# A change to a kernel

A Trainium2 kernel in Tile. Each change is traced through the code before it is run; then its result is given, and at the end why.

## The inputs

From the reference program:

~~~python
D_MODEL = 1024
BATCH = 1
SEQ = 512
DEPTH = 2
N_BRANCH = 4
MIX_W = D_MODEL // N_BRANCH
HEAD_DIM = 64
CONV_A_K = 31
NA_HEADS = MIX_W // HEAD_DIM
NA_ROWS = 8
NA_COLS = 16
GRID_W = 64
DIL_HEADS = MIX_W // HEAD_DIM
DIL_PAIRS = ((128, 1), (512, 4), (2048, 16))
SWA_Q_HEADS = MIX_W // HEAD_DIM
SWA_KV_HEADS = SWA_Q_HEADS // 2
SWA_WINDOW = 128
Q_BLOCK = 128
ROPE_THETA = 500000.0
ROPE_DIMS = HEAD_DIM // 4
D_FF = 2816
FFN_CONV_K = 3
EPS = 1e-6
NEG_INF = -1e30
IN_SIZES = (
    N_BRANCH * D_MODEL,
    2 * MIX_W,
    3 * NA_HEADS * HEAD_DIM,
    3 * DIL_HEADS * HEAD_DIM,
    SWA_Q_HEADS * HEAD_DIM,
    2 * SWA_KV_HEADS * HEAD_DIM,
)
N_IN = sum(IN_SIZES)
IN_SPLITS = [int(s) for s in np.cumsum(IN_SIZES)[:-1]]
kernel_name = 'hybrid_gated_parallel_encoder'
_drawn_inputs = setup_inputs
def setup_inputs(seed: int = 0) -> dict:
    key = jax.random.key(seed)
    ks = jax.random.split(key, 24)
    f32 = jnp.float32
    def nrm(k, shape, scale):
        return jax.random.normal(k, shape, f32) * scale
    def gain(k, shape):
        return 1.0 + 0.02 * jax.random.normal(k, shape, f32)
    return {
        'x': nrm(ks[0], (BATCH, SEQ, D_MODEL), 1.0),
        'g_mix': gain(ks[1], (DEPTH, D_MODEL)),
        'w_in': nrm(ks[2], (DEPTH, D_MODEL, N_IN), D_MODEL ** -0.5),
        'gate_b': nrm(ks[3], (DEPTH, N_BRANCH, D_MODEL), 0.01),
        'a_conv_w': nrm(ks[4], (DEPTH, CONV_A_K, MIX_W), CONV_A_K ** -0.5),
        'a_conv_b': nrm(ks[5], (DEPTH, MIX_W), 0.01),
        'a_ln_g': gain(ks[6], (DEPTH, MIX_W)),
        'a_ln_b': nrm(ks[7], (DEPTH, MIX_W), 0.01),
        'na_qn': gain(ks[8], (DEPTH, HEAD_DIM)),
        'na_kn': gain(ks[9], (DEPTH, HEAD_DIM)),
        'na_rpb': nrm(ks[10], (DEPTH, NA_HEADS, 2 * NA_ROWS - 1, 2 * NA_COLS - 1), 0.1),
        'dil_qn': gain(ks[11], (DEPTH, HEAD_DIM)),
        'dil_kn': gain(ks[12], (DEPTH, HEAD_DIM)),
        'swa_qn': gain(ks[13], (DEPTH, HEAD_DIM)),
        'swa_kn': gain(ks[14], (DEPTH, HEAD_DIM)),
        'swa_sink': nrm(ks[15], (DEPTH, SWA_Q_HEADS), 1.0),
        'w_branch': nrm(ks[16], (DEPTH, N_BRANCH, MIX_W, D_MODEL), MIX_W ** -0.5),
        'w_out': nrm(ks[17], (DEPTH, D_MODEL, D_MODEL), D_MODEL ** -0.5),
        'g_ffn': gain(ks[18], (DEPTH, D_MODEL)),
        'w_up': nrm(ks[19], (DEPTH, D_MODEL, 2 * D_FF), D_MODEL ** -0.5),
        'ffn_conv_w': nrm(ks[20], (DEPTH, FFN_CONV_K, 2 * D_FF), FFN_CONV_K ** -0.5),
        'ffn_conv_b': nrm(ks[21], (DEPTH, 2 * D_FF), 0.01),
        'w_down': nrm(ks[22], (DEPTH, D_FF, D_MODEL), D_FF ** -0.5),
    }
def setup_inputs(seed=0):
    import zlib
    import numpy as np
    out = dict(_drawn_inputs(seed))
    spreads = {}
    factors = {'g_mix': 4.214,
     'gate_b': 8.0,
     'a_conv_b': 5.786,
     'a_ln_g': 4.534,
     'a_ln_b': 8.0,
     'na_qn': 8.0,
     'na_kn': 8.0,
     'na_rpb': 5.194,
     'dil_qn': 8.0,
     'dil_kn': 8.0,
     'swa_qn': 8.0,
     'swa_kn': 8.0,
     'swa_sink': 8.0,
     'g_ffn': 2.801,
     'ffn_conv_b': 5.59}
    for name, (base, spread) in spreads.items():
        noise = np.random.default_rng([zlib.crc32(name.encode()), seed]).standard_normal(out[name].shape)
        drawn = base * np.exp(spread * noise) if base else spread * noise
        out[name] = __import__('jax').numpy.asarray(drawn.astype(out[name].dtype))
    for name, factor in factors.items():
        out[name] = (out[name] * factor).astype(out[name].dtype)
    return out
~~~

## The kernel

This version passes the check below. Parts that the changes do not touch are left out, as marked.

~~~python
from contextlib import ExitStack
from itertools import chain
import numpy as np
import concourse.bass as bass
from concourse import mybir
F32 = mybir.dt.float32
F32R = mybir.dt.float32r
I32 = mybir.dt.int32
AF = mybir.ActivationFunctionType
ALU = mybir.AluOpType
AX = mybir.AxisListType
PSUM = bass.MemoryType.PSUM
P = 128
L = 2
D = 1024
S = 512
KT = D // P
NB = S // P
DFF = 2816
NF = DFF // P
NP2 = 8
NK = NF - 2 * NP2
EPS = 1e-6
BIG = 1e30
EB = 4
LAG = 3
FIRST = 4000
_PAR = {}
_npar = 0
# ... lines 30 to 33 left out
NPAR = _npar
C_ID, C_ONE, C_COS, C_SIN, C_DIL, C_SWA = 0, 128, 136, 200, 264, 1160
NCST = 1544
NRES = C_DIL
WARM = 18
PHASE = 24
ORDER = (1, 2, 3, 0)
COL_A, COL_NA, COL_DIL, COL_SWA = 4096, 4608, 5376, 6144
def weight_units():
# ... lines 43 to 55 left out
    for d in range(8):
        units.append(('out', d, 1024))
    for i in range(NF):
        units.append(('up', i * P, 1024))
        units.append(('up', DFF + i * P, 1024))
    units.extend(('rows', (k0, h), 1024) for h in range(2) for k0 in range(0, NK, 2))
    units.extend(('quad', NK + 2 * j, 2048) for j in range(NP2))
    return units
UNITS = weight_units()
WLEN = sum(u[2] for u in UNITS) * P
def pack_weights(w_in, w_branch, w_out, w_up, w_down):
    out = np.empty((L, WLEN), np.float32)
    for l in range(L):
        off = 0
        for kind, a, n in UNITS:
# ... lines 71 to 87 left out
            dst.reshape(src.shape)[...] = src
    return out
def pack_params(i):
    out = np.empty((L, P, NPAR), np.float32)
    def put(l, name, arr):
        out[l, :, _PAR[name]:_PAR[name] + arr.shape[1]] = arr
    for l in range(L):
# ... lines 95 to 104 left out
        for name in ('na_qn', 'na_kn', 'dil_qn', 'dil_kn', 'swa_qn', 'swa_kn'):
            g = i[name][l]
            if not name.startswith('na'):
                rope.append(g[:16])
                g = np.concatenate([np.ones(16, np.float32), g[16:]])
# ... lines 110 to 112 left out
        put(l, 'sink', np.broadcast_to(i['swa_sink'][l], (P, 4)))
    return out
def na_tables(rpb):
    c_of = np.arange(S) // 8
    r_of = np.arange(S) % 8
    parts = []
    pad = np.concatenate([rpb.reshape(L, 4, -1), np.full((L, 4, 1), -BIG, np.float32)], -1)
    for blk, k0, k1 in ((1, 64, 320), (0, 0, 256), (3, 256, 512)):
        q = blk * P + np.arange(P)
        k = np.arange(k0, k1)
        cq, rq, ck, rk = c_of[q][:, None], r_of[q][:, None], c_of[k][None], r_of[k][None]
        cs = np.clip(cq - 8, 0, 48)
        ok = (ck >= cs) & (ck < cs + 16)
        idx = np.where(ok, (rk - rq + 7) * 31 + np.where(ok, ck - cq + 15, 0), 15 * 31)
        parts.append(pad[:, :, idx])
    return np.ascontiguousarray(np.concatenate(parts, -1), np.float32)
def constants():
    c = np.zeros((P, NCST), np.float32)
    c[:, C_ID:C_ID + P] = np.eye(P)
    c[:, C_ONE:C_ONE + 8] = 1.0
    p = np.arange(P)[:, None]
    d = np.arange(896)[None] - p - 384
    cnt = (np.abs(d) <= 64).astype(int) + ((d % 4 == 0) & (np.abs(d) <= 256)) + (d % 16 == 0)
    c[:, C_DIL:C_DIL + 896] = np.where(cnt > 0, np.log(np.maximum(cnt, 1)), -BIG)
    d = np.arange(384)[None] - P - p
    c[:, C_SWA:C_SWA + 384] = np.where(np.abs(d) <= 128, 0.0, -BIG)
    inv = np.power(500000.0, -(np.arange(0, 16, 2) / 16.0)).astype(np.float32)
    ang = (np.arange(S, dtype=np.float32)[:, None] * inv[None]).astype(np.float32).astype(np.float64)
    cos, sin = np.cos(ang), np.sin(ang)
    c[:, C_COS:C_COS + 64] = np.concatenate([cos, cos], 1).reshape(NB, P, 16).transpose(1, 0, 2).reshape(P, 64)
    c[:, C_SIN:C_SIN + 64] = np.concatenate([sin, -sin], 1).reshape(NB, P, 16).transpose(1, 0, 2).reshape(P, 64)
    return c
class Trunk:
    LOOK = 2
    def __init__(self, nc, tc, X0, xT, W, PAR, TB, CST, out):
        self.nc, self.tc = nc, tc
        self.X0, self.xT, self.W, self.PAR, self.TB, self.CST, self.out = X0, xT, W, PAR, TB, CST, out
    def weights(self, upto, ahead=3000, parts=1, queue=None):
        nc = self.nc
        while self.w_emitted < min(upto, len(self.w_list)):
            n, pieces = self.w_list[self.w_emitted]
            with self.tc.high_priority(offset=ahead):
                if n == 0:
                    n = 1024
                    raw = self.fp.tile([P, 1024], F32, name="w_raw", tag="w_more", bufs=2)
                else:
                    raw = self.wpool.tile([P, 1024], F32, name="w_raw", tag="w_raw", bufs=2)
                hi = self.wpool.tile([P, 1024], F32R, name="w_hi", tag="w_hi", bufs=3)
                lo = self.wpool.tile([P, 1024], F32R, name="w_lo", tag="w_lo", bufs=3)
# ... lines 162 to 176 left out
    def unit(self):
        self.weights(self.w_used + self.LOOK)
        self.w_used += 1
        return self.w_ready.pop(0)
    def mm(self):
        return self.psum.tile([P, 512], F32, name="mm", tag="mm", bufs=4)
    def aux(self):
        return self.psum.tile([P, 512], F32, name="aux", tag="aux", bufs=4)
    def prod(self, ps, wh, wl, xh, xl, start, stop):
        mm = self.nc.tensor.matmul
        mm(ps, lhsT=wh, rhs=xh, start=start, stop=False)
        mm(ps, lhsT=wh, rhs=xl, start=False, stop=False)
        self.last_mm = mm(ps, lhsT=wl, rhs=xh, start=False, stop=stop)
    def after_mm(self, ins):
        info = mybir.DependencyInfo(mybir.DependencyClass.NoSync, mybir.DependencyReason.SCHED_ONLY)
        self.tc.add_manual_dep(ins.ins, self.last_mm.ins.name, info, reason="pace")
    def first(self):
        return self.tc.high_priority(offset=FIRST)
    def block(self, ps):
        hi, lo = self.unit()
        for k in range(KT):
            s = slice(k * P, (k + 1) * P)
            self.prod(ps, hi[:, s], lo[:, s], self.Xh[k], self.Xl[k], k == 0, k == KT - 1)
            if k == KT // 2 - 1:
                self.tick()
    def rsqrt(self, pool, x, shape, y):
        v = self.nc.vector
        ii = pool.tile(shape, I32, name="rs_i", tag="rs_i", bufs=2)
        q = pool.tile(shape, F32, name="rs_q", tag="rs_q", bufs=2)
        v.tensor_single_scalar(ii, x.bitcast(I32), 1, ALU.logical_shift_right)
        v.tensor_scalar(y.bitcast(I32), ii, -1.0, float(0x5f3759df), ALU.mult, ALU.add)
        for _ in range(3):
            v.scalar_tensor_tensor(q, y, -0.5, y, ALU.mult, ALU.mult)
            v.tensor_tensor(q, q, x, ALU.mult)
            v.scalar_tensor_tensor(y, q, 1.5, y, ALU.add, ALU.mult)
    def par(self, name, i, rows=slice(None)):
        c = _PAR[name] + i
        return self.prm[rows, c:c + 1]
    def start_norm(self, g):
        self.gains = lambda d: self.par(g, d)
        self.sqacc = self.norm.tile([P, S + PHASE], F32, name="sqacc", tag="RB", bufs=1)[:, :S]
        self.Xh, self.Xl = [], []
    def norm_tile(self, d, xn, pool, lead=False):
        nc = self.nc
        g = self.gains(d)
        xh = self.xpool.tile([P, S], F32R, name=f"xh{d}", tag=f"xh{d}", bufs=1)
        xl = self.xpool.tile([P, S], F32R, name=f"xl{d}", tag=f"xl{d}", bufs=1)
# ... lines 224 to 234 left out
        else:
            sq = pool.tile([P, S], F32, name="sq", tag=self.sq_tag, bufs=2)
            nc.scalar.activation(sq, xn, AF.Square)
            nc.vector.tensor_tensor(self.sqacc, self.sqacc, sq, ALU.add)
    def finish_norm(self, delay, later=0, mid=0):
        nc = self.nc
        sqacc = self.sqacc
        self.rstd = self.norm.tile([P, NB], F32, name="rstd", tag="rstd", bufs=2)
        rstd = self.rstd
        def work():
# ... lines 245 to 250 left out
            with self.first():
                v = self.norm.tile([P, NB], F32, name="ms", tag="ms", bufs=2)
                nc.vector.tensor_scalar(v, ps[:, 0:NB], 1.0 / D, EPS, ALU.mult, ALU.add)
                self.rsqrt(self.norm, v, [P, NB], rstd)
            row = self.dram.tile([S], F32, name="row", tag="row", bufs=2)
# ... lines 256 to 262 left out
            self.RB = self.norm.tile([P, S + PHASE], F32, name="RB", tag="RB", bufs=1)[:, :S]
# ... lines 264 to 267 left out
    def glu(self):
        nc = self.nc
        for j in range(2):
            u = self.gp.tile([P, 542], F32, name="cv", tag="cv", bufs=4)
# ... lines 272 to 275 left out
            t = self.gp.tile([P, S], F32, name="t1", tag="t1", bufs=2)
            nc.vector.tensor_tensor(t, ps, self.RB, ALU.mult)
            th = self.gp.tile([P, S], F32, name="th", tag="th", bufs=3)
# ... lines 279 to 282 left out
            a = self.gp.tile([P, S], F32, name="t1", tag="t1", bufs=2)
# ... lines 284 to 287 left out
    def conv(self):
# ... lines 289 to 291 left out
        for j in range(2):
            u = self.glu_u[j]
            acc = self.gp.tile([P, 542], F32, name="cv", tag="cv", bufs=4)[:, :S]
# ... lines 295 to 302 left out
        mv = self.norm.tile([P, NB, 2], F32, name="mv", tag="mv", bufs=1)
        st = self.norm.tile([P, NB, 6], F32, name="bst", tag="bst", bufs=1)
# ... lines 305 to 316 left out
        ve = self.norm.tile([P, NB], F32, name="ms", tag="ms", bufs=2)
        v.tensor_scalar(ve, mv[:, :, 1], 1.0, EPS, ALU.mult, ALU.add)
        r = self.norm.tile([P, NB], F32, name="rln", tag="rln", bufs=1)
# ... lines 320 to 322 left out
        for h in range(2):
            un = self.gp.tile([P, 542], F32, name="cv", tag="cv", bufs=4)
# ... lines 325 to 332 left out
        for j in range(2):
# ... lines 334 to 338 left out
            z = self.gp.tile([P, 542], F32, name="cv", tag="cv", bufs=4)
            nc.scalar.activation(z[:, :S], ps, AF.Identity, scale=self.par('ln_g', j), bias=self.par('ln_b', j))
            th = self.gp.tile([P, S], F32, name="th", tag="th", bufs=3)
# ... lines 342 to 347 left out
    def y_tiles(self):
        return [self.gp.tile([P, 2, S], F32R, name=n, tag=n, bufs=2) for n in ("yh", "yl")]
    def token_major(self, evac, banks=None):
        pss = [(banks or self.mm)() for _ in range(NB)]
        mm = self.nc.tensor.matmul
        def prods(b, k):
            t, s = slice(b * P, (b + 1) * P), slice((k % 2) * S, (k % 2 + 1) * S)
            mm(pss[b], lhsT=self.Xh[k][:, t], rhs=hi[:, s], start=k == 0, stop=False)
            mm(pss[b], lhsT=self.Xh[k][:, t], rhs=lo[:, s], start=False, stop=False)
            self.last_mm = mm(pss[b], lhsT=self.Xl[k][:, t], rhs=hi[:, s], start=False, stop=k == KT - 1)
# ... lines 358 to 363 left out
        hi, lo = self.unit()
# ... lines 365 to 373 left out
    def qk_stats(self, Q, nq, nk, rope):
        nc = self.nc
        v = nc.vector
        H = nq + nk
        ss = self.ap.tile([P, NB, 8], F32, name="ss", tag="ss", bufs=2)
        Qv = [q[:, :H * 64].rearrange("p (h e) -> p h e", e=64) for q in Q]
        g = nc.gpsimd
        for b in range(NB):
            tag, bufs = ("e", EB) if rope is None else ("sqq", 2)
            sq = self.ap.tile([P, S], F32, name="sqq", tag=tag, bufs=bufs)
            nc.scalar.activation(sq[:, :H * 64], Q[b][:, :H * 64], AF.Square)
            v.tensor_reduce(ss[:, b, :H], sq[:, :H * 64].rearrange("p (h e) -> p h e", e=64), AX.X, ALU.add)
            if rope is not None:
                A = self.ap.tile([P, 8, 16], F32, name="rA", tag="rA", bufs=1)
                B = self.ap.tile([P, 8, 16], F32, name="rB", tag="rB", bufs=1)
# ... lines 389 to 404 left out
    def qk_norm(self, Q, nq, nk, gcol):
        nc = self.nc
        v = nc.vector
        QS, KH, KL = (self.ap.tile([P, 4, S], F32R, name=n, tag=n, bufs=1) for n in ("QS", "KH", "KL"))
# ... lines 409 to 412 left out
        def pair(j):
            ps = self.aux()
            for b in range(NB):
                nc.tensor.transpose(out=ps[:, b * P:(b + 1) * P], in_=Q[b][:, j * P:(j + 1) * P],
                                    identity=self.ident)
            return ps
        def split(ps, rows, g, hi, lo):
            src = nat(ps[rows])
            nc.scalar.activation(ord_(hi), src, AF.Copy, scale=g)
            v.scalar_tensor_tensor(ord_(lo), src, g, ord_(hi.bitcast(F32)), ALU.mult, ALU.subtract)
# ... lines 423 to 428 left out
        for n, todo in enumerate(steps):
# ... lines 430 to 442 left out
    def rsqrt8(self, ss, H):
        x = ss[:, :, :H]
        v = self.nc.vector
        y = self.ap.tile([P, NB, 8], F32, name="r8_y", tag="r8_y", bufs=2)
        q = self.ap.tile([P, NB, 8], F32, name="r8_q", tag="r8_q", bufs=1)
# ... lines 448 to 456 left out
    def new_Q(self):
        return [self.ap.tile([P, S], F32, name="Q", tag="Q", bufs=4) for _ in range(NB)]
    def new_V(self):
        return self.ap.tile([P, NB, 4, P], F32R, name="V", tag="V", bufs=2)
    def evac_v(self, V, b, ps, nh):
        nc = self.nc
        s = self.rstd[:, b:b + 1]
        src = ps.rearrange("p (h e) -> p h e", e=64)
        nc.scalar.activation(V[:, :nh, 0:64], src, AF.Copy, scale=s)
        nc.vector.scalar_tensor_tensor(V[:, :nh, 64:128], src, s, V[:, :nh, 0:64].bitcast(F32), ALU.mult,
                                       ALU.subtract)
    def evac_q(self, Q, n=S):
        def evac(b, ps):
            self.nc.scalar.activation(Q[b][:, :n], ps[:, :n], AF.Copy, scale=self.rstd[:, b:b + 1])
        return evac
    def project_qk(self):
        Q = self.new_Q()
        self.token_major(self.evac_q(Q))
        return Q
    def project_v(self, Vn, Vd):
        vn = self.ap.tile([P, 2, 2, 4, P], F32R, name="pt", tag="pt", bufs=2)
        turn = self.dram.tile([S // 8, 8, 4 * P], F32, name="turn", tag="turn", bufs=1)
        def evac(b, ps):
            t = vn[:, b // 2, b % 2]
            self.evac_v(t, b, ps[:, :256], 4)
            for e in range(2):
                self.nc.sync.dma_start(turn[:, 2 * b + e],
                                       t[64 * e:64 * e + 64].bitcast(F32).rearrange("p h x -> p (h x)"))
            self.evac_v(Vd[:, b], b, ps[:, 256:], 4)
        self.token_major(evac)
        self.Vs = [self.gp.tile([P, S], F32, name="mx", tag="mx", bufs=8).bitcast(F32R) for _ in range(3)]
# ... lines 488 to 492 left out
    def na_biases(self, l, wait):
        for _ in range(wait):
            yield
        mx = lambda: self.gp.tile([P, S], F32, name="mx", tag="mx", bufs=8)
        ends = [mx() for _ in range(4)]
        mids = [mx(), self.bias_tile()]
        for h in range(4):
            m = mids[h // 2][:, h % 2 * 256:(h % 2 + 1) * 256]
            self.nc.sync.dma_start(m, self.TB[l, h][:, 0:256])
            self.nc.sync.dma_start(ends[h], self.TB[l, h][:, 256:768])
            self.tabs[h] = (m, ends[h])
    def bias_tile(self, c=None, n=896):
        t = self.ap.tile([P, 896], F32, name="tab", tag="tab", bufs=1)
        if c is not None:
            self.nc.sync.dma_start(t[:, :n], self.CST[:, c:c + n])
        return t
    def project_swa(self, V):
        Q = self.new_Q()
        copy = self.evac_q(Q, 384)
        def evac(b, ps):
            copy(b, ps)
            self.evac_v(V[:, b], b, ps[:, 384:512], 2)
        self.token_major(evac)
        return Q
    def beside(self, g):
        done = []
        def work():
            yield from g
            done.append(True)
        def wait():
            while not done:
                yield
        self.side.append(work())
        return wait()
    def attention(self, kind, V, yi):
        nc = self.nc
        v = nc.vector
        QS, KH, KL = self.qk
        V = [V[:, b].rearrange("p h x -> p (h x)") for b in range(NB)]
# ... lines 532 to 538 left out
        def scores(h, i):
# ... lines 540 to 553 left out
            e = self.ap.tile([P, S], F32, name="e", tag="e", bufs=EB)
            mx = self.ap.tile([P, 1], F32, name="mx", tag="rl", bufs=4)
            nm = self.ap.tile([P, 1], F32, name="nm", tag="nm", bufs=4)
# ... lines 557 to 561 left out
            ls = self.ap.tile([P, 1], F32, name="ls", tag="ls", bufs=4)
            nc.scalar.activation(e[:, :n], e[:, :n], AF.Exp, bias=nm, accum_out=ls)
            if kind == 'swa':
                sk = self.ap.tile([P, 1], F32, name="sk", tag="sk", bufs=4)
                nc.scalar.activation(sk, self.par('sink', h), AF.Exp, bias=nm)
                nc.scalar.activation(ls, sk, AF.Identity, bias=ls)
            rl = self.ap.tile([P, 1], F32, name="rl", tag="rl", bufs=4)
# ... lines 569 to 571 left out
        def transposes(h, i, e):
            hf = i not in pairs[0]
            u = pairs[hf].index(i)
            if u == 0:
                pts[h, hf] = self.ap.tile([P, 2, 4, 256], F32R, name="pt", tag="pt", bufs=2)
# ... lines 577 to 590 left out
        def values(h, hf):
# ... lines 592 to 597 left out
            for n, (kb, qs) in enumerate(kbs):
# ... lines 599 to 601 left out
                if kind != 'dil':
                    nc.tensor.matmul(po.rearrange("p (t q) -> p t q", t=2)[:, :, qs], lhsT=vs, rhs=pt[:, :, kb, qs],
                                     start=n == 0, stop=last)
                    continue
                nc.tensor.matmul(po[:, qs], lhsT=vs, rhs=pt[:, 0, kb, qs], start=n == 0, stop=False)
                nc.tensor.matmul(po[:, qs], lhsT=vs, rhs=pt[:, 1, kb, qs], start=False, stop=last)
            if h % 2 == 0 and hf == 0:
                yfs[h // 2] = self.ap.tile([P, S], F32, name="yf", tag="yf", bufs=1)
# ... lines 610 to 613 left out
            tmp = self.ap.tile([64, 256], F32, name="ytmp", tag="ytmp", bufs=1)
            with self.first():
                nc.scalar.activation(tmp, po[64:128, :256], AF.Copy)
                v.tensor_tensor(rows, two(po[0:64, :256]), two(tmp), ALU.add)
                if kind != 'dil':
                    v.tensor_tensor(rows, two(po[0:64, 256:]), rows, ALU.add)
            if h % 2 == 1 and hf == 1:
                j = h // 2
                s_, oh, ol = yf, yh[:, j, :], yl[:, j, :]
                if kind == 'na':
                    s_ = yf.rearrange("p (c r) -> p r c", r=8)
                    oh, ol = (t.rearrange("p (r c) -> p r c", r=8) for t in (oh, ol))
                nc.scalar.activation(oh, s_, AF.Copy)
                v.tensor_tensor(ol, s_, oh.bitcast(F32), ALU.subtract)
        items = [(h, i) for h in range(4) for i in pairs[0] + pairs[1]]
        es, n = {}, len(items)
        for t in range(n + LAG + 2):
            if t >= LAG + 3 and (t - LAG) % 2 == 1:
                h, i = items[t - LAG - 3]
                values(h, i not in pairs[0])
            if LAG <= t < n + LAG:
                transposes(*items[t - LAG], es.pop(t - LAG))
            if t < n:
                es[t] = scores(*items[t])
            if t == n + LAG + 1:
                self.Y[yi] = (yh, yl)
            yield 'free' if t == n - 2 else None
    def gates(self, n):
        nc = self.nc
        v = nc.vector
        ths = []
        for d in range(8):
            ps = self.mm()
            self.block(ps)
            t1 = self.gp.tile([P, S], F32, name="t1", tag="t1", bufs=2)
            v.tensor_tensor(t1, ps, self.RB, ALU.mult)
            th = self.gp.tile([P, S], F32, name="th", tag="th", bufs=3)
            nc.scalar.activation(th, t1, AF.Tanh, scale=0.5, bias=self.gbh[:, n * 8 + d:n * 8 + d + 1])
            ths.append(th)
            self.tick()
            if d in (2, 6):
# ... lines 655 to 659 left out
    def branch(self, n, d, bu, th):
        nc = self.nc
        v = nc.vector
        while self.Y[n] is None:
            self.tick()
        yh, yl = self.Y[n]
# ... lines 666 to 669 left out
        if n == ORDER[0]:
            m = self.gp.tile([P, S], F32, name="mx", tag="mx", bufs=8)
            self.mixed.append(m)
            v.scalar_tensor_tensor(m, th, 1.0, ps, ALU.add, ALU.mult)
            return
        m = self.mixed[d]
        t = self.gp.tile([P, S], F32, name="t1", tag="t1", bufs=2)
        v.scalar_tensor_tensor(t, th, 1.0, ps, ALU.add, ALU.mult)
        (v if n == ORDER[3] and d >= 6 else nc.gpsimd).tensor_tensor(m, m, t, ALU.add)
        if n == ORDER[3]:
            mh = self.op.tile([P, S], F32R, name=f"mh{d}", tag=f"mh{d}", bufs=1)
            ml = self.op.tile([P, S], F32R, name=f"ml{d}", tag=f"ml{d}", bufs=1)
            nc.scalar.activation(mh, m, AF.Copy, scale=0.5)
            v.scalar_tensor_tensor(ml, m, 0.5, mh.bitcast(F32), ALU.mult, ALU.subtract)
            self.MH.append((mh, ml))
    def tick(self):
        for g in list(self.side):
            with self.tc.issue_after(self.last_mm.ins):
                r = next(g, 'end')
            if r == 'end':
                self.side.remove(g)
            if r in ('end', 'free') and g is self.head:
                self.head = None
                self.activate()
        return bool(self.side)
    def activate(self):
        if self.head is None and self.waiting:
            self.head = self.waiting.pop(0)
            self.side.append(self.head)
    def queue(self, g):
        self.waiting.append(g)
        self.activate()
    def finish(self, g):
        while g in self.side or g in self.waiting:
            self.tick()
    def update(self, d, ps, pool):
        nc = self.nc
        xr = pool.tile([P, S], F32, name="xr", tag="xr", bufs=2)
        nc.sync.dma_start(xr, self.xres[d])
        xn = pool.tile([P, S], F32, name="xn", tag="xn", bufs=2)
        nc.vector.tensor_tensor(xn, ps, xr, ALU.add)
        nc.sync.dma_start(self.xnew[d], xn)
        self.norm_tile(d, xn, pool)
    def new_res(self):
        return [self.dram.tile([P, S], F32, name=f"res{d}", tag=f"res{d}", bufs=2) for d in range(KT)]
    def ffn(self, l, last):
        nc = self.nc
        v = nc.vector
        U = []
        for i in range(4):
            u = self.fp.tile([P, 514 + (4 * PHASE if i == 3 else 0)], F32, name=f"U{i}", tag=f"U{i}", bufs=1)
            nc.gpsimd.memset(u[:, 0:1], 0.0)
            nc.gpsimd.memset(u[:, 513:514], 0.0)
            U.append(u)
        F = []
        self.load_quad(l, 0)
        for i in range(NF):
            ys, pss = [], []
            for s in range(2):
                pss.append(self.mm())
                self.block(pss[s])
                self.tick()
            if i > 0 and i % 2 == 0 and i // 2 <= NP2:
                with self.tc.issue_after(self.last_mm.ins):
                    self.weight_sums(l, i // 2 - 1)
            for s in range(2):
                c = i + s * NF
                ps = pss[s]
                u = U[(2 * i + s) % 4]
                v.tensor_tensor(u[:, 1:513], ps, self.RB, ALU.mult)
                y = self.fp.tile([P, S], F32, name=f"cy{s}", tag=f"cy{s}", bufs=2)
                w = lambda t: self.par('ffn_conv_w', c * 3 + t)
                nc.scalar.activation(y, u[:, 1:513], AF.Identity, scale=w(1), bias=self.par('ffn_conv_b', c))
                v.scalar_tensor_tensor(y, u[:, 0:512], w(0), y, ALU.mult, ALU.add)
                v.scalar_tensor_tensor(y, u[:, 2:514], w(2), y, ALU.mult, ALU.add)
                ys.append(y)
                if s == 0:
                    th = self.fp.tile([P, S], F32, name="fth", tag="fth", bufs=2)
                    nc.scalar.activation(th, y, AF.Tanh, scale=0.5)
                    v.scalar_tensor_tensor(y, th, 1.0, y, ALU.add, ALU.mult)
            f = ys[1]
            fh = self.fp.tile([P, S], F32R, name=f"fh{i}", tag=f"fh{i}", bufs=1)
            late = i >= NK
            fl = self.fp.tile([P, S], F32 if late else F32R, name=f"fl{i}", tag=f"fl{i}", bufs=1)
            if last and i % 2 == 1 and i // 2 < KT:
                self.turn_res(i // 2)
            if late:
                v.scalar_tensor_tensor(fl, ys[0], 0.5, f, ALU.mult, ALU.mult)
                F.append((fh, fl))
                continue
            v.tensor_tensor(f, f, ys[0], ALU.mult)
            nc.scalar.activation(fh, f, AF.Copy, scale=0.5)
            v.scalar_tensor_tensor(fl, f, 0.5, fh.bitcast(F32), ALU.mult, ALU.subtract)
            F.append((fh, fl))
        return F
    def turn_res(self, d):
        nc = self.nc
        xr = self.fp.tile([P, S], F32, name="xr", tag="xr", bufs=2)
        nc.sync.dma_start(xr, self.xres[d])
        xn = self.fp.tile([P, S], F32, name="xn", tag="xn", bufs=2)
        nc.vector.transpose(xn, xr)
        rows = self.resT.rearrange("(i a) c -> a i c", a=32)
        for q in range(4):
            nc.sync.dma_start(rows[:, :, d * P + 32 * q:d * P + 32 * q + 32],
                              xn[32 * q:32 * q + 32].rearrange("a (i b) -> a i b", b=32))
    def last_units(self, l):
        quad = lambda j, q: self.quads[l][j][:, q * S:(q + 1) * S]
        sums = lambda j, a, b: self.sums[l][j][:, a * S:b * S]
        units = []
        for j in range(NP2):
            units.append(lambda j=j: [quad(j, 0), sums(j, 0, 1)])
            units.append(lambda j=j: [sums(j, 1, 3)])
        for f in (lambda j: quad(j, 2), lambda j: sums(j, 3, 4), lambda j: quad(j, 3)):
            units.extend(lambda f=f, j=j: [f(j), f(j + 1)] for j in range(0, NP2, 2))
        self.w_list.extend((1024 * (n % 4 < 2), u) for n, u in enumerate(units))
    def load_quad(self, l, j):
        self.quad = [self.fp.tile([P, 1024], F32, name="quad", tag="w_more", bufs=2) for _ in range(2)]
        for q in range(2):
            self.nc.gpsimd.dma_start(self.quad[q], self.quads[l][j][:, q * 1024:(q + 1) * 1024])
    def weight_sums(self, l, j):
        v = self.nc.vector
        (b11, b12), (b21, b22) = ((t[:, :S], t[:, S:]) for t in self.quad)
        t3, t2 = (self.fp.tile([P, S], F32, name=f"t{n}", tag=f"s4{n}{j % 2 * 2}", bufs=1) for n in 'hl')
        self.after_mm(v.tensor_tensor(t3, b22, b12, ALU.subtract))
        v.tensor_tensor(b12, b12, b11, ALU.subtract)
        v.tensor_tensor(t2, b22, b12, ALU.subtract)
        v.tensor_tensor(b21, b21, t2, ALU.subtract)
        self.sums[l][j] = self.dram.tile([P, 4 * S], F32, name=f"sums{j}", tag=f"sums{j}", bufs=1)
        for n, t in enumerate((t2, b12, t3, b21)):
            self.nc.gpsimd.dma_start(self.sums[l][j][:, n * S:(n + 1) * S], t)
        if j + 1 < NP2:
            self.load_quad(l, j + 1)
    def split_pair(self, F, j, got):
        nc = self.nc
        v = nc.vector
        i = NK + 2 * j
        (ih, fi), (kh, fk) = F[i:i + 2]
        il, kl = (self.fp.tile([P, S], F32R, name=f"lo{t}", tag=t, bufs=n)
                  for t, n in ((("lo", 2),) * 2 if j == 0 else ((f"fl{i - 2}", 1), (f"fl{i - 1}", 1))))
        ah, al = (self.xpool.tile([P, S], F32R, name=f"{t}{j}", tag=f"{t}{j}", bufs=1) for t in ("xh", "xl"))
        if j % 2 == 0:
            got['b'] = [self.fp.tile([P, S], F32R, name=f"s4{n}{j}", bufs=1,
                                     tag=f"s4{n}{j}" if j < 4 else f"f{n}{(j - 4) // 2}") for n in 'hl']
        lo, hi = slice(0, 256), slice(256, 512)
        bh, bl = (t[:, (lo, hi)[j % 2]] for t in got['b'])
        a = self.fp.tile([P, S], F32, name="fth", tag="fth", bufs=2)
        def split(h, l, x):
            nc.scalar.activation(h, x, AF.Copy)
            v.tensor_tensor(l, x, h.bitcast(F32), ALU.subtract)
        v.tensor_tensor(a[:, lo], fi[:, hi], fk[:, hi], ALU.add)
        v.tensor_tensor(fi[:, hi], fi[:, lo], fi[:, hi], ALU.subtract)
        v.tensor_tensor(a[:, hi], a[:, lo], fi[:, lo], ALU.subtract)
        split(ih, il, fi)
        split(ah, al, a)
        split(kh, kl, fk)
        v.tensor_tensor(fk[:, lo], fk[:, lo], a[:, hi], ALU.subtract)
        split(bh, bl, fk[:, lo])
        cut = lambda h, l, c: [(h[:, c + b * P:c + (b + 1) * P], l[:, c + b * P:c + (b + 1) * P]) for b in range(2)]
        got[j] = {'a11': cut(ih, il, 0), 's3': cut(ih, il, 256), 'a12': cut(kh, kl, 0), 'a22': cut(kh, kl, 256),
                  's1': cut(ah, al, 0), 's2': cut(ah, al, 256), 's4': cut(bh, bl, 0)}
    def down(self, F, last):
        nc = self.nc
        v = nc.vector
        mm = nc.tensor.matmul
        def prod(ps, x, w, c, start, stop, again=False):
            cols = slice(c * S, (c + 1) * S)
            mm(ps, lhsT=x[0], rhs=w[0][:, cols], start=start, stop=False, skip_group_check=again)
            mm(ps, lhsT=x[0], rhs=w[1][:, cols], start=False, stop=False, skip_group_check=again)
            self.last_mm = mm(ps, lhsT=x[1], rhs=w[0][:, cols], start=False, stop=stop, skip_group_check=again)
        got, todo = {}, list(range(NP2))
        xt = {}
        names = [('U', i) for i in range(4)] + [('cy', 0), ('cy', 1)] * 2
        for h in range(2):
            pss = [(self.mm if h == 0 else self.aux)() for _ in range(NB)]
            for b in range(NB):
                kind, i = names.pop(0)
                w = 514 + (4 * PHASE if i == 3 else 0) if kind == 'U' else S
                t = self.fp.tile([P, w], F32, name=f"{kind}{i}", tag=f"{kind}{i}", bufs=1 if kind == 'U' else 2)
                xt[b, h] = t[:, :S]
                if last:
                    nc.sync.dma_start(xt[b, h], self.resT[b * P:(b + 1) * P, h * S:(h + 1) * S])
            for k0 in range(0, NK, 2):
                w = self.unit()
                for b, k in ([(b, k) for b in range(NB) for k in range(2)] if k0 + 2 == NK else
                             [(b, k) for k in range(2) for b in range(NB)]):
                    t = slice(b * P, (b + 1) * P)
                    prod(pss[b], [f[:, t] for f in F[k0 + k]], w, k, k0 + k == 0, k0 + k == NK - 1)
                    if k0 + k == NK - 1 and last:
                        v.tensor_tensor(xt[b, h], pss[b], xt[b, h], ALU.add)
                    elif k0 + k == NK - 1:
                        nc.scalar.activation(xt[b, h], pss[b], AF.Copy)
                if todo:
                    self.split_pair(F, todo.pop(0), got)
        A, B = ([self.mm() for _ in range(2)] for _ in range(2))
        E, C = ([self.aux() for _ in range(2)] for _ in range(2))
        for j in range(NP2):
            while len(got) < 3 or j not in got or todo and todo[0] <= j:
                self.split_pair(F, todo.pop(0), got)
            if todo:
                self.split_pair(F, todo.pop(0), got)
            for ops in (((A, 'a11', 0), (B, 's2', 1)), ((C, 's1', 0), (E, 's3', 1))):
                w = self.unit()
                for banks, x, c in ops:
                    for b in range(2):
                        prod(banks[b], got[j][x][b], w, c, j == 0, j == NP2 - 1)
        u = [self.fp.tile([P, S], F32, name="xn", tag="xn", bufs=2) for _ in range(2)]
        for b in range(2):
            nc.scalar.activation(u[b], A[b], AF.Copy)
        for b in range(2):
            v.tensor_tensor(u[b], u[b], B[b], ALU.add)
# ... lines 880 to 882 left out
        for b in range(2):
            for t in (xt[2 + b, 1], xt[b, 1], xt[2 + b, 0]):
                v.tensor_tensor(t, t, u[b], ALU.add)
            if last:
                self.store(xt, 2 + b, 1)
        for banks, x, n, h in ((A, 'a12', 0, 0), (E, 'a22', 2, 0), (C, 's4', 0, 1)):
            end = NP2 - 4 * (banks is C)
            for j in range(0, end, 2):
                w = self.unit()
                for e in range(2):
                    for b in range(2):
                        prod(banks[b], got[j + e][x][b], w, e, False, j + e == NP2 - 1, True)
                if banks is C and not last:
                    for d in (j, j + 1):
                        self.update(d, self.turn_back(xt, d), self.fp)
            ws = [self.unit() for _ in range(end, NP2, 2)]
            for b in range(2):
                for j in range(end, NP2):
                    prod(banks[b], got[j][x][b], ws[(j - end) // 2], j % 2, False, j == NP2 - 1, True)
                v.tensor_tensor(xt[n + b, h], xt[n + b, h], banks[b], ALU.add)
                if last:
                    self.store(xt, n + b, h)
        def rest():
            for d in range(4, KT):
                self.update(d, self.turn_back(xt, d), self.fp)
                if d % 2 == 1:
                    yield
        if not last:
            self.side.append(rest())
    def turn_back(self, xt, d):
        ps = self.mm()
        for b in range(NB):
            self.nc.tensor.transpose(out=ps[:, b * P:(b + 1) * P],
                                     in_=xt[b, d // 4][:, d % 4 * P:(d % 4 + 1) * P], identity=self.ident)
        return ps
    def store(self, xt, b, h):
        self.nc.sync.dma_start(self.out[b * P:(b + 1) * P, h * S:(h + 1) * S], xt[b, h])
    def run(self):
        nc, tc = self.nc, self.tc
        with ExitStack() as st:
            pool = lambda name, **k: st.enter_context(tc.tile_pool(name=name, bufs=1, **k))
            self.const = pool("const")
            self.xpool = pool("xparts")
            self.wpool = pool("weights")
            self.norm = pool("norm")
            self.psum = pool("psum", space=PSUM)
            self.dram = pool("dram", space=bass.MemoryType.DRAM)
            self.w_list = []
            self.quads, self.sums = [], []
            for l in range(L):
# ... lines 933 to 940 left out
                self.quads.append(quads)
                self.sums.append([None] * NP2)
                self.last_units(l)
            self.w_emitted = self.w_used = 0
            self.first_hi = None
            self.w_ready = []
            self.side, self.waiting, self.head = [], [], None
            self.cst = self.const.tile([P, NRES], F32, name="cst", tag="cst", bufs=1)
            self.ident = self.cst[:, C_ID:C_ID + P]
            self.prm = self.const.tile([P, NPAR], F32, name="prm", tag="prm", bufs=1)
            warm = self.const.tile([P, 1], F32, name="warm", tag="warm", bufs=1)
            with tc.tile_pool(name="first", bufs=1, reuse_waits="tile") as first:
                z = first.tile([P, 256], F32R, name="zero", tag="zero", bufs=1)
# ... lines 954 to 960 left out
                x0 = first.tile([P, KT + S], F32, name="x0", tag="x0", bufs=1)
                self.gains = lambda d: x0[:, d:d + 1]
                for d in range(KT):
                    if d == 0:
                        xn = x0[:, KT:]
                        for s in (slice(0, KT + 256), slice(KT + 256, KT + S)):
                            nc.sync.dma_start(x0[:, s], self.X0[:, s])
                    else:
                        xn = first.tile([P, S], F32, name="xn", tag="xn", bufs=7)
# ... lines 970 to 979 left out
                self.finish_norm(7, 10)
            self.xres = [self.X0[:, KT:]] + [self.xT[d] for d in range(KT - 1)]
            for l in range(L):
                self.layer(l)
    def load_prm(self, l):
        self.prm = self.const.tile([P, NPAR], F32, name="prm", tag="prm", bufs=1)
        self.nc.sync.dma_start(self.prm, self.PAR[l])
    def layer(self, l):
        tc = self.tc
        last = l == L - 1
        self.Y, self.mixed, self.MH, self.glu_u = [None] * 4, [], [], []
        with tc.tile_pool(name="gate", bufs=1, reuse_waits="tile") as self.gp:
            with tc.tile_pool(name="attn", bufs=1, reuse_waits="tile") as self.ap:
                self.scratch = lambda: self.gp.tile([P, S], F32, name="raw", tag="t1", bufs=2)
                pss = self.token_major(None, self.aux) if l == 0 else self.early
                Q = self.new_Q()
                for b in range(NB):
                    self.evac_q(Q)(b, pss[b])
                with self.first():
                    for _ in self.qk_stats(Q, 4, 4, None):
                        pass
                self.derive_params()
                V = self.new_V()
                self.tabs = [None] * 4
                self.queue(chain(self.na_biases(l, 3 if l else 5), self.qk_norm(Q, 4, 4, 0),
                                 self.attention('na', V, 1)))
                Vd = self.new_V()
                self.project_v(V, Vd)
                Q = self.project_qk()
# ... lines 1009 to 1012 left out
                V = self.new_V()
                Q = self.project_swa(V)
                ready = self.beside(self.qk_stats(Q, 4, 2, 2))
                self.queue(chain(ready, self.qk_norm(Q, 4, 2, 4), self.attention('swa', V, 3)))
                for n in ORDER[:3]:
                    self.gates(n)
                while self.side:
                    self.tick()
            with tc.tile_pool(name="outp", bufs=1, reuse_waits="tile") as self.op:
                self.gates(ORDER[3])
                self.xnew = self.new_res()
                self.start_norm('g_ffn')
                for d in range(0, KT, 2):
                    cuts = (0, KT - 2, KT) if d == 0 else (0, KT)
                    pss, ws = [self.mm(), self.mm()], []
                    for k0, k1 in zip(cuts, cuts[1:]):
                        for e in range(2):
                            if k0 == 0:
                                ws.append(self.unit())
                            hi, lo = ws[e]
                            for k in range(k0, k1):
                                s = slice(k * P, (k + 1) * P)
                                self.prod(pss[e], hi[:, s], lo[:, s], self.MH[k][0], self.MH[k][1], k == 0,
                                          k == KT - 1)
                            if k1 == KT:
                                self.update(d + e, pss[e], self.op)
                self.xres = self.xnew
                self.finish_norm(1)
        if last:
            self.resT = self.dram.tile([S, D], F32, name="resT", tag="resT", bufs=1)
        with tc.tile_pool(name="ffn", bufs=1, reuse_waits="tile") as self.fp:
            self.scratch = lambda: self.fp.tile([P, S], F32, name="raw", tag="cy0", bufs=2)
            F = self.ffn(l, last)
            if last:
                self.down(F, True)
                return
            self.load_prm(l + 1)
            self.xnew = self.new_res()
            self.sq_tag = "fth"
            self.start_norm('g_mix')
            self.down(F, False)
            self.finish_norm(5, 8, 4)
            self.early = self.token_major(None, self.aux)
            self.xres = self.xnew
            self.sq_tag = "sq"
    def derive_params(self):
        nc = self.nc
        gb = self.const.tile([P, 32], F32, name="gbh", tag="gbh", bufs=2)
        o = _PAR['gate_b']
        nc.vector.tensor_scalar(gb, self.prm[:, o:o + 32], 0.5, None, ALU.mult)
        self.gbh = gb
        o = _PAR['qkg']
        qg = self.const.tile([P, 6], F32, name="qg", tag="qg", bufs=2)
        for t in range(6):
            nc.vector.tensor_scalar(qg[:, t:t + 1], self.prm[:, o + t:o + t + 1], 0.125 if t % 2 == 0 else 1.0,
                                    None, ALU.mult)
        self.qg = qg
        o = _PAR['ropeg']
        self.rope_c, self.rope_s = [], []
        for t in range(4):
            g = self.prm[:, o + 16 * t:o + 16 * t + 16].unsqueeze(1).broadcast_to([P, NB, 16])
            for c0, lst, nm in ((C_COS, self.rope_c, 'rc'), (C_SIN, self.rope_s, 'rs')):
                r = self.const.tile([P, NB, 16], F32, name=f"{nm}{t}", tag=f"{nm}{t}", bufs=1)
                nc.vector.tensor_tensor(r, self.cst[:, c0:c0 + 64].rearrange("p (b e) -> p b e", b=NB), g, ALU.mult)
                lst.append(r)
def kernel(**inputs):
    import concourse.bacc as _bacc
    import concourse.tile as _tile
    from concourse.bass_utils import run_bass_kernel_spmd as _run
    i = {k: np.asarray(a) for k, a in inputs.items()}
    arrays = {
        'X0': np.concatenate([i['g_mix'][0].reshape(KT, P).T, i['x'][0].T[:P]], 1),
        'xT': np.ascontiguousarray(i['x'][0].T.reshape(KT, P, S)[1:]),
        'W': pack_weights(i['w_in'], i['w_branch'], i['w_out'], i['w_up'], i['w_down']),
        'PAR': pack_params(i),
        'TB': na_tables(i['na_rpb']),
        'CST': constants(),
    }
    nc = _bacc.Bacc("TRN2", target_bir_lowering=False, num_devices=1)
    args = [nc.dram_tensor(k, a.shape, F32, kind="ExternalInput").ap() for k, a in arrays.items()]
    out = nc.dram_tensor("out", (S, D), F32, kind="ExternalOutput").ap()
    with _tile.TileContext(nc) as tc:
        Trunk(nc, tc, *args, out).run()
    r = _run(nc, [arrays], core_ids=[0])
    return np.asarray(r.results[0]["out"]).reshape(1, S, D)
~~~

## The check

Each version is built for the chip and then run in the instruction-level simulator with its race detector on. The run must end, and the outputs must be finite and agree with the reference within bounds. A version can fail by a data race, a semaphore race, a deadlock, NaN or inf, wrong values, a read of memory that it has not written, or a refusal by the build. The simulator fills memory that was never written with NaN and refuses most reads of bytes that still belong to an earlier tile. Tile gives a tile its slot at its first write; tiles of one tag take their slots in the order in which the code first writes them, while other ready work may be reordered; a deadlock over slots is found when the kernel is built. The race detector takes semaphore waits and drains, with what follows from them, as order. Queue order serves between TensorE's matmuls and transposes, except in the row-tile case below; on another engine it does not order a compute instruction's write after an earlier compute instruction's read, whatever the distance. It also counts as data races, when nothing orders them, two engines on one PSUM bank and 32-partition quadrant, reads included; two matmuls from different row tiles of one tiling mode into one bank and quadrant; and two Pool instructions in which different Q7 cores both read or both write the same 16 partitions, the cores being counted from each operand's start partition. A wait on an engine's compute instruction covers its earlier compute instructions. Most reads of SBUF or PSUM bytes last written under another tensor's name are refused, padding included.

## Change 1, to the kernel above

~~~diff
--- before.py
+++ after.py
@@ -18,8 +18,9 @@
 NB = S // P
 DFF = 2816
 NF = DFF // P
-NP2 = 8
+NP2 = 10
 NK = NF - 2 * NP2
+EARLY = 4
 EPS = 1e-6
 BIG = 1e30
 EB = 4
@@ -721,7 +722,7 @@
             nc.gpsimd.memset(u[:, 0:1], 0.0)
             nc.gpsimd.memset(u[:, 513:514], 0.0)
             U.append(u)
-        F = []
+        F, self.got = [], {}
         self.load_quad(l, 0)
         for i in range(NF):
             ys, pss = [], []
@@ -744,23 +745,25 @@
                 v.scalar_tensor_tensor(y, u[:, 2:514], w(2), y, ALU.mult, ALU.add)
                 ys.append(y)
                 if s == 0:
-                    th = self.fp.tile([P, S], F32, name="fth", tag="fth", bufs=2)
-                    nc.scalar.activation(th, y, AF.Tanh, scale=0.5)
-                    v.scalar_tensor_tensor(y, th, 1.0, y, ALU.add, ALU.mult)
+                    si = self.fp.tile([P, S], F32, name="fth", tag="fth", bufs=2)
+                    nc.scalar.activation(si, y, AF.Silu)
+                    ys[0] = si
             f = ys[1]
-            fh = self.fp.tile([P, S], F32R, name=f"fh{i}", tag=f"fh{i}", bufs=1)
-            late = i >= NK
-            fl = self.fp.tile([P, S], F32 if late else F32R, name=f"fl{i}", tag=f"fl{i}", bufs=1)
             if last and i % 2 == 1 and i // 2 < KT:
                 self.turn_res(i // 2)
-            if late:
-                v.scalar_tensor_tensor(fl, ys[0], 0.5, f, ALU.mult, ALU.mult)
+            if i >= NK:
+                fl = self.fp.tile([P, S], F32, name=f"fl{i}", tag=f"fl{i}", bufs=1)
+                v.tensor_tensor(fl, f, ys[0], ALU.mult)
+                F.append((None, fl))
+            else:
+                fh, fl = (self.fp.tile([P, S], F32R, name=f"{n}{i}", tag=f"{n}{i}", bufs=1) for n in ("fh", "fl"))
+                v.tensor_tensor(f, f, ys[0], ALU.mult)
+                nc.scalar.activation(fh, f, AF.Copy)
+                v.tensor_tensor(fl, f, fh.bitcast(F32), ALU.subtract)
                 F.append((fh, fl))
-                continue
-            v.tensor_tensor(f, f, ys[0], ALU.mult)
-            nc.scalar.activation(fh, f, AF.Copy, scale=0.5)
-            v.scalar_tensor_tensor(fl, f, 0.5, fh.bitcast(F32), ALU.mult, ALU.subtract)
-            F.append((fh, fl))
+            j = (i - NK) // 4 - 1
+            if i >= NK + 4 and (i - NK) % 4 == 0 and j < EARLY:
+                self.split_pair(F, j, self.got)
         return F
     def turn_res(self, d):
         nc = self.nc
@@ -799,20 +802,31 @@
             self.nc.gpsimd.dma_start(self.sums[l][j][:, n * S:(n + 1) * S], t)
         if j + 1 < NP2:
             self.load_quad(l, j + 1)
+    def pair_tags(self, j):
+        i = NK + 2 * j
+        x = [f"x{n}{d}" for d in range(KT) for n in 'hl']
+        own = [f"fh{i}", f"fh{i + 1}"]
+        late = [f"fh{NF - 6 + n}" for n in range(6)]
+        hi = {NP2 - 3: x[12:14], NP2 - 2: x[14:16], NP2 - 1: ["fh1", "fl1"]}.get(j, own)
+        lo = ["lo", "lo"] if j == 0 else [f"fl{i - 2}", f"fl{i - 1}"]
+        a = (["e0", "e1"], ["e2", "e3"], late[0:2], late[2:4])[j] if j < EARLY else x[2 * (j - EARLY):][:2]
+        s4 = (["e4", "e5"], late[4:6], ["s4h0", "s4l0"], ["s4h2", "s4l2"], ["fh0", "fl0"])[j // 2]
+        return hi + lo + a + s4
     def split_pair(self, F, j, got):
         nc = self.nc
         v = nc.vector
         i = NK + 2 * j
-        (ih, fi), (kh, fk) = F[i:i + 2]
-        il, kl = (self.fp.tile([P, S], F32R, name=f"lo{t}", tag=t, bufs=n)
-                  for t, n in ((("lo", 2),) * 2 if j == 0 else ((f"fl{i - 2}", 1), (f"fl{i - 1}", 1))))
-        ah, al = (self.xpool.tile([P, S], F32R, name=f"{t}{j}", tag=f"{t}{j}", bufs=1) for t in ("xh", "xl"))
+        fi, fk = F[i][1], F[i + 1][1]
+        def tile(t):
+            pool = self.xpool if t[0] == 'x' else self.fp
+            return pool.tile([P, S], F32R, name=f"p{t}", tag=t, bufs=2 if t == "lo" else 1)
+        tags = self.pair_tags(j)
+        ih, kh, il, kl, ah, al = (tile(t) for t in tags[:6])
         if j % 2 == 0:
-            got['b'] = [self.fp.tile([P, S], F32R, name=f"s4{n}{j}", bufs=1,
-                                     tag=f"s4{n}{j}" if j < 4 else f"f{n}{(j - 4) // 2}") for n in 'hl']
+            got['b'] = [tile(t) for t in tags[6:]]
         lo, hi = slice(0, 256), slice(256, 512)
         bh, bl = (t[:, (lo, hi)[j % 2]] for t in got['b'])
-        a = self.fp.tile([P, S], F32, name="fth", tag="fth", bufs=2)
+        a = self.fp.tile([P, S], F32, name="sum", tag="xr" if j < EARLY else "fth", bufs=2)
         def split(h, l, x):
             nc.scalar.activation(h, x, AF.Copy)
             v.tensor_tensor(l, x, h.bitcast(F32), ALU.subtract)
@@ -836,7 +850,7 @@
             mm(ps, lhsT=x[0], rhs=w[0][:, cols], start=start, stop=False, skip_group_check=again)
             mm(ps, lhsT=x[0], rhs=w[1][:, cols], start=False, stop=False, skip_group_check=again)
             self.last_mm = mm(ps, lhsT=x[1], rhs=w[0][:, cols], start=False, stop=stop, skip_group_check=again)
-        got, todo = {}, list(range(NP2))
+        got, todo = self.got, list(range(EARLY, NP2))
         xt = {}
         names = [('U', i) for i in range(4)] + [('cy', 0), ('cy', 1)] * 2
         for h in range(2):
@@ -863,8 +877,6 @@
         A, B = ([self.mm() for _ in range(2)] for _ in range(2))
         E, C = ([self.aux() for _ in range(2)] for _ in range(2))
         for j in range(NP2):
-            while len(got) < 3 or j not in got or todo and todo[0] <= j:
-                self.split_pair(F, todo.pop(0), got)
             if todo:
                 self.split_pair(F, todo.pop(0), got)
             for ops in (((A, 'a11', 0), (B, 's2', 1)), ((C, 's1', 0), (E, 's3', 1))):
@@ -892,7 +904,7 @@
                 for e in range(2):
                     for b in range(2):
                         prod(banks[b], got[j + e][x][b], w, e, False, j + e == NP2 - 1, True)
-                if banks is C and not last:
+                if banks is C and not last and j < 4:
                     for d in (j, j + 1):
                         self.update(d, self.turn_back(xt, d), self.fp)
             ws = [self.unit() for _ in range(end, NP2, 2)]
@@ -1088,7 +1100,7 @@
         'TB': na_tables(i['na_rpb']),
         'CST': constants(),
     }
-    nc = _bacc.Bacc("TRN2", target_bir_lowering=False, num_devices=1)
+    nc = _bacc.Bacc("TRN2", target_bir_lowering=False, num_devices=1, dynamic_dma_scratch_size=4096)
     args = [nc.dram_tensor(k, a.shape, F32, kind="ExternalInput").ap() for k, a in arrays.items()]
     out = nc.dram_tensor("out", (S, D), F32, kind="ExternalOutput").ap()
     with _tile.TileContext(nc) as tc:
~~~

### Trace

1. The hunks, in order.
   - Constants: `NP2 = 10`, so `NK = 22 - 20 = 2`; new `EARLY = 4`.
   - `ffn` start: `self.got = {}`.
   - `ffn` body: `AF.Silu` into a `fth` tile replaces Tanh plus a vector op. `fh{i}` is allocated only for `i < 2`, the 0.5 factors go, and `split_pair` is called inside the loop for j = 0..3.
   - `pair_tags`: tags from `fh*`, `fl*`, `x*`, `s4*`, `lo` and new `e0`..`e5`.
   - `split_pair`: all tiles come from those tags; `a` moves to tag `xr` for early pairs.
   - `down`: `got` starts with the early pairs, `todo` is 4..9, and the catch-up `while` is gone.
   - The C loop updates only for `j < 4`.
   - `Bacc` gets `dynamic_dma_scratch_size=4096`.

2. Arithmetic of the activation. Before, y(1+tanh(y/2)) carried twice silu, and 0.5 was applied later. Now `ys[0] = si` holds silu and the product is plain, `v.tensor_tensor(fl, f, ys[0], ALU.mult)`; every 0.5 on this path went with the Tanh. For i = 0, 1, `fh` is a Copy of f and `fl` is f minus it. The values agree. `Silu` is a ScalarE function by the Trainium skill's page on activation LUTs, with SBUF in and out. That page warns that a function missing from the active set gives wrong results, and says the compiler back end places a load before every activation that needs one.

3. When are early pairs split? The guard `i >= NK + 4 and (i - NK) % 4 == 0` gives i = 6, 10, 14, 18 and j = 0, 1, 2, 3. Pair j reads F[2+2j] and F[3+2j]: F[2], F[3] at i = 6; F[8], F[9] at i = 18. All are appended earlier. `fi, fk = F[i][1], F[i + 1][1]` never touches the `None`.

4. Tags by hand.

   | j | hi | lo | a | s4 |
   |---|---|---|---|---|
   | 0 | fh2, fh3 | lo ×2 | e0, e1 | e4, e5 |
   | 1 | fh4, fh5 | fl2, fl3 | e2, e3 | as j=0 |
   | 2 | fh6, fh7 | fl4, fl5 | fh16, fh17 | fh20, fh21 |
   | 3 | fh8, fh9 | fl6, fl7 | fh18, fh19 | as j=2 |
   | 4 | fh10, fh11 | fl8, fl9 | xh0, xl0 | s4h0, s4l0 |
   | 7 | xh6, xl6 | fl14, fl15 | xh3, xl3 | s4h2, s4l2 |
   | 8 | xh7, xl7 | fl16, fl17 | xh4, xl4 | fh0, fl0 |
   | 9 | fh1, fl1 | fl18, fl19 | xh5, xl5 | as j=8 |

   No live tag repeats. `fh16`..`fh21` are no longer taken by `ffn`, since late i append `(None, fl)`. The s4 tuple has five entries and j//2 reaches 4.

5. Could a one-slot tag wait on a reader emitted later? The second `fl4` tile (j = 2, i = 14) needs F[4][1] finished; its readers are in `split_pair` j = 1, at i = 10. The same holds at j = 9: `fl18` is read last by j = 8. In `split_pair`, `got[j]` cuts only `ih, il, kh, kl, ah, al, bh, bl`, never `fi` or `fk`, so no matmul holds the old tile. Each release is emitted before the reuse.

6. `fh0, fl0, fh1, fl1` hold F[0], F[1], which the two `h` passes read. With NK = 2 each pass has one trip, k0 = 0, and pops one pair: j = 4, then j = 5. Iterations 0..3 of the next loop pop 6, 7, 8, 9. So `fh0` is reused at iteration 2 and `fh1` at iteration 3, both after the h = 1 matmuls. At iteration j the needed pair is present: 0..3 early, 4 and 5 from the passes, 6 popped at iteration 0. Removing the `while` loses nothing.

7. x tags. The `Xh`, `Xl` tiles are read by `block` until i = 21; pairs j ≥ 4 are split only in `down`, so the order is right. At the other end, layer 0's C loop calls `update` for d = 0..3, whose `norm_tile` takes xh0..xl3. Those held the a tiles of j = 4..7, feeding only `s1` and `s2`, consumed in the first j loop. `xh6`..`xl7` hold hi parts, whose last use is `'a22'` on E, before C. `rest()` takes d = 4..7 after that. No cycle appears.

8. Is `s4h0` still in use by `weight_sums`? It runs at even i with `i // 2 <= NP2`, so i = 2..20 gives j = 0..9, all ten. Its last tiles, s4h0/s4l0 from j = 8 and s4h2/s4l2 from j = 9, are stored by the DMAs in the same call. The j = 4 and j = 6 splits come later in `down`, with Tile's dependency on those DMAs. Every `self.sums[l][j]` therefore exists before a last unit's lambda asks for it: those units are first emitted by the look-ahead at the second rows unit.

9. Unit counts. `last_units` makes 20, then 5 + 5 + 5. `down` takes two per j for 20, then five for A, five for E, and for C `end = 6` gives three plus two in `ws`. The order matches quad 2, sum 3, quad 3. `ws[(j - end) // 2]` takes indices 0, 0, 1, 1 for j = 6..9. Two held units plus one look-ahead fit `w_hi` with three buffers. Packing of the quads is partly left out and is not guessed at.

10. PSUM groups. The rows groups start at k = 0 and stop at k = 1, once per bank. Strassen groups start at j = 0 and stop at j = 9 of the first `j` loop. With `j < 4` the C trip at j = 4 does not turn columns d = 4, 5, whose `xt[b, 1]` is not final until C is added; `rest()` handles 4..7 once. The two rows are neither doubled nor skipped.

11. The `xr` tag: `turn_res` runs at odd i up to 15, the early `sum` tiles at even i. Each is consumed by its own call, so two slots in code order suffice. `fth` alternates between `si`, the later `sum` and, in layer 0, `sq`; each has its readers in the same stretch of code.

12. Space. New tags `e0`..`e5` add 6 × 2048 = 12288 bytes per partition to `fp`; the `fh`, `fl`, `s4`, `lo` tag sets keep their sizes. The Trainium skill's SBUF page puts the DMA descriptor scratch at 16 KiB, so 4096 returns 12288 bytes. The growth is exactly matched. Is the smaller ring enough? Printed Pool DMAs such as `self.quad[q]` move 128 rows of 4 KiB or 2 KiB, few descriptors each, and the printed reshaping DMAs run on `sync`. The skill warns of overflow with complex patterns on the Pool queue; these are not complex. It does not say the minimum size.

13. Weighing. No printed line reads early, reuses a live slot or miscounts a group. The riskiest new access is the reuse of `fh0`, `fl0`, `fh1`, `fl1` by pairs 8 and 9, closed by `todo` being `range(EARLY, NP2)` with only two pops in the rows passes. The residue is the scratch size and Silu's handling, neither shown to fail. The forecast is that the version passes.

Verdict before the run: it passes the check (chance of passing: 80 in 100).

### Result

The version passed the check. It also gave the right result on a Trainium2 chip.

## Why change 1 passed

A near version deadlocked:

~~~text
DeadlockException: Deadlock detected!
Tile xh4_7467 (needed by I-7469, InstActivation from kernel.py::229) is waiting for a slot of tag 'xh4' (without tag= or offset=, a tile's tag is its name) of pool 'xparts' (bufs=1); all of that tag's slots are held by xh4_7371.
Tile xh5_7484 (needed by I-7486, InstActivation from kernel.py::229) is waiting for a slot of tag 'xh5' (without tag= or offset=, a tile's tag is its name) of pool 'xparts' (bufs=1); all of that tag's slots are held by xh5_7388.
[cut]
~~~

From that version to this one:

~~~diff
--- before.py
+++ after.py
@@ -905,5 +905,5 @@
                     for b in range(2):
                         prod(banks[b], got[j + e][x][b], w, e, False, j + e == NP2 - 1, True)
-                if banks is C and not last:
+                if banks is C and not last and j < 4:
                     for d in (j, j + 1):
                         self.update(d, self.turn_back(xt, d), self.fp)
~~~

The easiest place to break is the C loop of `down`. `end = NP2 - 4 * (banks is C)` was 4 with `NP2 = 8`, so j took 0 and 2 and `update` covered d = 0..3. With `NP2 = 10`, `end` is 6 and j also takes 4. `rest()` still covers `range(4, KT)`.

The near version lacks `and j < 4`. At j = 4 it updates d = 4 and 5, and `rest()` then updates them again. `norm_tile` allocates `xh4` with `bufs=1`; the message shows `xh4_7467` waiting for a slot held by `xh4_7371`, and the same for `xh5`.

Likely, the first tile's readers are the projection matmuls, emitted after the second write. `token_major` reads `self.Xh[k]`; if each update appends (that line is left out), index 4 is the first `xh4` and index 6 the second. The first tile cannot be released before matmuls that need the second.

The rule comes from the message: a one-slot tag needs the old tile released before its next first write. `j < 4` restores one update per d. It also keeps `turn_back` from reading `xt[b, 1]` for b = 0, 1 before C is added; that wrong value was not run.

The other reuses hold because the old tiles' readers are emitted first.

The trace in hindsight. The forecast was right. Step 10 decided it: `j < 4` leaves d = 4..7 to `rest()`, so no row is updated twice. It argued from unfinished `xt[b, 1]` values and single coverage, and did not name the slot deadlock that doubling causes. Step 7 checked the x tags at the same place. 

Step 13 ranked the `fh0`..`fl1` reuse as riskiest, while the near run broke in the C loop. The result settles the open doubts on the 4096-byte scratch and on `Silu`, both in the simulator and on the chip. Step 9 left the quad packing open, since its lines are partly left out; the right output settles it.

To carry over. When a constant changes a loop's trip count, recount every side action inside the loop against the later code that does the remainder. An index handled twice on a one-slot tag can deadlock the build if the first tile's readers come after the second write.
